# A change to a kernel

A Trainium2 kernel in Tile for eight cores. Each change is traced through the code before it is run; then its result is given, and at the end why.

## The inputs

From the reference program:

~~~python
D_MODEL = 2048
BATCH = 1
SEQ = 512
DEPTH = 1
CHUNK = 64
Q_BLOCK = 128
SB_HEADS = 8
SB_HEAD_DIM = 128
D_SB = SB_HEADS * SB_HEAD_DIM
D_CONV = D_MODEL // 2
CONV_WIDTH = 31
D_FF = 4 * D_MODEL
EPS = 1e-6
IN_SPLITS = (D_SB, D_SB, D_SB, D_CONV, D_CONV, D_MODEL, D_MODEL)
D_IN = sum(IN_SPLITS)
kernel_name = "stickbreak_conformer_gated_hybrid"
_drawn_inputs = setup_float32
def setup_float32(seed: int = 0) -> dict:
    key = jax.random.key(0)
    ks = jax.random.split(key, 17)
    L = DEPTH
    nrm = lambda k, shape, fan_in: jax.random.normal(k, shape, jnp.float32) * (fan_in ** -0.5)
    gain = lambda k, shape: 1.0 + 0.02 * jax.random.normal(k, shape, jnp.float32)
    small = lambda k, shape: 0.02 * jax.random.normal(k, shape, jnp.float32)
    return {
        "x": jax.random.normal(ks[0], (BATCH, SEQ, D_MODEL), jnp.float32),
        "g_pre_mix": gain(ks[1], (L, D_MODEL)),
        "w_in": nrm(ks[2], (L, D_MODEL, D_IN), D_MODEL),
        "b_in": small(ks[3], (L, D_IN)),
        "w_dw": nrm(ks[4], (L, CONV_WIDTH, D_CONV), CONV_WIDTH),
        "b_dw": small(ks[5], (L, D_CONV)),
        "g_conv_ln": gain(ks[6], (L, D_CONV)),
        "b_conv_ln": small(ks[7], (L, D_CONV)),
        "w_sb_out": nrm(ks[8], (L, D_SB, D_MODEL), D_SB),
        "w_conv_out": nrm(ks[9], (L, D_CONV, D_MODEL), D_CONV),
        "w_o": nrm(ks[10], (L, D_MODEL, D_MODEL), D_MODEL),
        "g_post_mix": gain(ks[11], (L, D_MODEL)),
        "g_pre_mlp": gain(ks[12], (L, D_MODEL)),
        "w_up": nrm(ks[13], (L, D_MODEL, D_FF), D_MODEL),
        "w_down": nrm(ks[14], (L, D_FF, D_MODEL), D_FF),
        "g_post_mlp": gain(ks[15], (L, D_MODEL)),
    }
def setup_float32(seed=0):
    import zlib
    import numpy as np
    out = dict(_drawn_inputs(seed))
    spreads = {}
    factors = {'g_pre_mix': 2.985,
     'g_conv_ln': 15.006,
     'b_conv_ln': 15.854,
     'g_post_mix': 10.698,
     'g_pre_mlp': 42.163,
     'g_post_mlp': 55.548,
     'b_in': 4.075,
     'b_dw': 5.563}
    for name, (base, spread) in spreads.items():
        noise = np.random.default_rng([zlib.crc32(name.encode()), seed]).standard_normal(out[name].shape)
        drawn = base * np.exp(spread * noise) if base else spread * noise
        out[name] = __import__('jax').numpy.asarray(drawn.astype(out[name].dtype))
    for name, factor in factors.items():
        out[name] = (out[name] * factor).astype(out[name].dtype)
    return out
def setup_inputs():
    return {k: jnp.asarray(v).astype(jnp.bfloat16) for k, v in setup_float32(0).items()}
~~~

## The kernel

This version passes the check below. Parts that the changes do not touch are left out, as marked.

~~~python
from concourse import mybir
import concourse.bass as bass
from concourse.masks import make_identity, make_lower_triangular
AX = ("core_a", "core_b", "hbm")
def input_shard_spec():
    col = (None, None, AX)
    return {
        "x": (None, AX, None),
        "w_sb_out": col, "w_conv_out": col, "w_o": col, "w_up": col,
        "w_down": (None, AX, None), "w_dw": col,
        "b_dw": (None, AX), "g_conv_ln": (None, AX), "b_conv_ln": (None, AX),
    }
def kernel(tc, ins, outs):
    E = mybir.EngineType
    with tc.manual_schedule(engines={E.PE, E.DVE, E.Activation, E.Pool, E.SP}):
        body(tc, ins, outs[0])
def body(tc, ins, out):
    nc = tc.nc
    bf = mybir.dt.bfloat16
    f32 = mybir.dt.float32
    AF = mybir.ActivationFunctionType
    ALU = mybir.AluOpType
    AXX = mybir.AxisListType.X
    G = [list(range(8))]
    EPS = 1e-6
    ISQ = 1.0 / (128 ** 0.5)
    x, w_in, b_in = ins["x"], ins["w_in"], ins["b_in"]
    V, S, P, T, SP = nc.vector, nc.scalar, nc.gpsimd, nc.tensor, nc.sync
    with tc.sbuf_pool(name="sb", bufs=1) as sb, tc.sbuf_pool(name="tmp", bufs=3) as tmp, \
            tc.psum_pool(name="mm", bufs=6) as mm:
        cmA = tc.sbuf_pool(name="pA", bufs=1)
        pA = cmA.__enter__()
        def bank(name):
            return mm.tile([128, 512], f32, name=name, tag="mm")
        def bank2(name):
            return mm.tile([128, 512], f32, name=name, tag="m2", bufs=2)
        def tbank(name):
            return mm.tile([128, 1024], bf, name=name, tag="mm")
        def ev(name):
            return tmp.tile([128, 512], f32, name=name, tag="evac")
        def jb(name, n=512):
            return tmp.tile([128, n], bf, name=name, tag="jb", padded_shape=[128, 512]) if n != 512 else tmp.tile([128, 512], bf, name=name, tag="jb")
        xs = pA.tile([128, 8, 128], bf, name="xs")
        vg = pA.tile([16, 128], bf, name="vg")
        vrow = pA.tile([50, 128], bf, name="vrow")
        vdyn = pA.tile([13, 128], bf, name="vdyn")
        xh = x[0].rearrange("t (j h c) -> h t j c", h=2, c=256)
        xs4 = xs[:].rearrange("p (j i) c -> p j (i c)", i=2)
        def load_x(eng, h, j0, j1):
            eng.dma_start(out=xs4[64 * h:64 * h + 64, j0:j1], in_=xh[h, :, j0:j1])
# ... lines 51 to 56 left out
        ident = sb.tile([128, 128], bf, name="ident")
        make_identity(nc, ident[:])
        wba = sb.tile([128, 2, 16, 128], bf, name="wba", tag="W0")
        wkq = sb.tile([128, 2, 16, 128], bf, name="wkq", tag="W1")
        wv = pA.tile([128, 16, 128], bf, name="wv")
        wg = [sb.tile([128, 16, 256], bf, name=f"wg{i}", tag=f"W{2 + i}") for i in range(2)]
        def load_w(dst, base, width, j0, j1):
            SP.dma_start(out=dst[:, 2 * j0:2 * j1], in_=w_in[0, 256 * j0:256 * j1, bass.ds(pid * width + base, width)].rearrange("(k p) c -> p k c", p=128))
        def load_ba(j0, j1):
            load_w(wba[:, 0], 4096, 128, j0, j1)
            load_w(wba[:, 1], 3072, 128, j0, j1)
        def hold(ap):
            P.memset(ap, 0.0)
        wsc = sb.tile([128, 2, 8, 256], bf, name="wsc", tag="WSC")
        wo = sb.tile([128, 16, 256], bf, name="wo", tag="WO")
        load_ba(0, 2)
        S.dma_start(out=vrow[0:16], in_=ins["g_pre_mlp"][0].rearrange("(r c) -> r c", c=128))
        S.dma_start(out=vrow[19:50], in_=ins["w_dw"][0])
        S.dma_start(out=vrow[18:19], in_=ins["b_dw"][:])
        S.dma_start(out=vrow[16:17], in_=ins["g_conv_ln"][:])
        S.dma_start(out=vrow[17:18], in_=ins["b_conv_ln"][:])
# ... lines 78 to 101 left out
        def loads4():
            for g in range(2, 4):
                load_up(sb, g, True)
            for i, s_ in enumerate(("g_post_mlp", "g_post_mix")):
                SP.dma_start(out=g8[:, i], in_=ins[s_][0].rearrange("(b f) -> b f", b=8))
        wup = {}
        def load_up(pool, g, tag=None):
            w_ = pool.tile([128, 2, 1024], bf, name=f"wup{g}", tag=tag if isinstance(tag, str) else f"wup{g}")
            if tag:
                hold(w_[0:1, 0, 0:2])
            SP.dma_start(out=w_[:], in_=ins["w_up"][0, 256 * g:256 * g + 256].rearrange("(k p) c -> p k c", p=128))
            wup[g] = w_
        gpm = sb.tile([128, 256], bf, name="gpm")
        gpo = sb.tile([128, 256], bf, name="gpo")
        g8 = sb.tile([8, 2, 256], bf, name="g8")
        onesf = sb.tile([128, 128], f32, name="onesf")
        V.memset(onesf[:], 1.0)
        mh = sb.tile([128, 4], f32, name="mh")
        V.memset(mh[:], -0.5)
        onesb = sb.tile([128, 1], bf, name="onesb")
        V.memset(onesb[:], 1.0)
        inv2048 = sb.tile([8, 128], f32, name="inv2048")
        V.memset(inv2048[:], 1.0 / 2048)
        e4 = sb.tile([128, 1], f32, name="e4")
        V.memset(e4[:], 4 * EPS)
        negones = pA.tile([128, 128], bf, name="negones")
        V.memset(negones[:], -1.0)
        msk = pA.tile([128, 128], bf, name="msk")
        V.memset(msk[:], 1.0)
        eps1 = sb.tile([128, 1], f32, name="eps1")
        V.memset(eps1[:], EPS)
        up = pA.tile([128, 542], bf, name="up")
        V.memset(up[:, 0:30], 0.0)
        xT = sb.tile([128, 4, 8, 4, 64], bf, name="xT")
        xg0 = sb.tile([128, 2, 8, 2, 64], bf, name="xg0", tag="XG0")
        xg = [None] + [sb.tile([128, 8, 4, 64], bf, name=f"xg{i}", tag=f"XG{i}") for i in range(1, 4)]
        R = sb.tile([128, 512], f32, name="R")
        stc = pA.tile([128, 8, 8], f32, name="stc")
        og = [sb.tile([128, 8, 256], bf, name=f"og{i}", tag=f"X{i}") for i in range(2)]
        ug = [sb.tile([128, 8, 256], bf, name=f"ug{i}", tag=f"X{i + 2}") for i in range(2)]
        cm1 = tc.collective(replica_groups=G, shared_outs=[xT[:], xg0[:], R[:], stc[:], *[t[:] for t in xg[1:] + og + ug]], sems=12)
        cc = cm1.__enter__()
        def XG(k):
            return xg0[:, k // 2, :, k % 2] if k < 4 else xg[k // 4][:, :, k % 4]
        sel64 = pA.tile([128, 64], f32, name="sel64")
        V.tensor_tensor(sel64[:], ident[:, 0:64], ident[:, 64:128], ALU.add)
        vgt = sb.tile([128, 16], f32, name="vgt")
        vt = sb.tile([128, 50], f32, name="vt")
        vh = sb.tile([128, 50], f32, name="vh")
        vd = sb.tile([128, 13], f32, name="vd")
        vdh = sb.tile([128, 13], f32, name="vdh")
        ss = sb.tile([128, 4], f32, name="ss")
        xgo = pA.tile([128, 16, 64], bf, name="xgo")
        xTo = pA.tile([128, 16, 64], bf, name="xTo")
        xTg = pA.tile([128, 16, 64], bf, name="xTg")
        Ro = pA.tile([128, 64], f32, name="Ro")
        pb = bank("pb")
        pa = bank("pa")
        warm = bank("warm")
        def warmup(n):
            for _ in range(n):
                T.matmul(warm[:, 0:128], ident[:], ident[:], start=True, stop=True)
        def mm512(p_, w_, k, **kw):
            T.matmul(p_[:].rearrange("p (r s) -> p r s", r=8), w_, XG(k), **kw)
        def ba(k0, k1):
            for w, p_ in ((0, pb), (1, pa)):
                for k in range(k0, k1):
                    mm512(p_, wba[:, w, k], k, start=(k == 0), stop=(k == 15))
        tp4 = []
        def expand_x(j, h=None):
            src_ = tp4[0][:, j]
            dst = xgo[:, 4 * j:4 * j + 4].rearrange("p (h i) s -> p h i s", h=2)
            g_ = vgt[:, 4 * j:4 * j + 4].rearrange("p (h i) -> p h i", h=2)
            if h is None:
                V.tensor_tensor(dst, src_, g_.unsqueeze(3).to_broadcast([128, 2, 2, 64]), ALU.mult)
            else:
                V.tensor_tensor(dst[:, h], src_[:, h], g_[:, h].unsqueeze(2).to_broadcast([128, 2, 64]), ALU.mult)
        def send_xg(i):
            k0, k1 = ((0, 2), (2, 4), (4, 8), (8, 12), (12, 16))[i]
            dst = xg0[:, i] if i < 2 else xg[i - 1][:]
            dst = dst.rearrange("p r k s -> p r (k s)")
            incs = cc.remote_dma_broadcast_einops(dst, xgo[:, k0:k1].rearrange("p k s -> p (k s)"), remote_sem=cc.sems[i], repeat="R p f -> S p R f")
            xinc.append((cc.sems[i], incs, dst))
        def wait_xg(i):
            s_, n_, d_ = xinc[i]
            cc.wait_inc(s_, n_, acquire=[d_])
        def sumsq(i, j0, j1):
            junk = pA.tile([128, 768], bf, name="junk", tag="junk")
            xi = xs[:, j0:j1].rearrange("p j c -> p (j c)")
            V.scalar_tensor_tensor(junk[:, 0:128 * (j1 - j0)], xi, 1.0, xi, ALU.mult, ALU.mult, accum_out=ss[:, i:i + 1])
        def gmm(p_, i, ct, k0, k1):
            for k in range(k0, k1):
                mm512(p_, wg[i][:, k, 128 * ct:128 * ct + 128], k, start=(k == 0), stop=(k == 15))
# ... lines 195 to 213 left out
        D64 = pA.tile([128, 64], f32, name="D64")
# ... lines 215 to 218 left out
        selb = sb.tile([128, 1032], bf, name="selb")
        V.memset(selb[:], 0.0)
        sel16 = sb.tile([128, 16], f32, name="sel16")
        V.tensor_reduce(sel16[:], ident[:].rearrange("p (b a) -> p a b", b=8), axis=AXX, op=ALU.add)
        V.tensor_copy(selb[:].rearrange("p (b c) -> p b c", c=129)[:, :, 0:128].rearrange("p b (a e) -> p b a e", e=8)[:, :, :, 0], sel16[:].unsqueeze(1).to_broadcast([128, 8, 16]))
        sel8 = sb.tile([128, 16], f32, name="sel8")
        V.tensor_reduce(sel8[:], ident[:].rearrange("p (a b) -> p a b", b=8), axis=AXX, op=ALU.add)
        sel2 = sb.tile([128, 128], f32, name="sel2")
        V.tensor_copy(sel2[:].rearrange("p (a b) -> p a b", b=8), sel8[:].unsqueeze(2).to_broadcast([128, 16, 8]))
        rep8 = sb.tile([8, 16, 8], bf, name="rep8")
        V.tensor_copy(rep8[:], ident[0:8, 0:8].unsqueeze(1).to_broadcast([8, 16, 8]))
        perm = sb.tile([128, 16, 8], bf, name="perm")
        V.tensor_copy(perm[:], ident[:].rearrange("p (b a) -> p a b", b=8))
        wait_xg(0)
        ba(0, 2)
        wait_xg(1)
        ba(2, 4)
        pss = bank("pss")
        T.matmul(pss[:, 0:64], onesf[:], D64[:], start=True, stop=True)
        S.activation(Ro[:], pss[:, 0:64], AF.Ln, scale=1.0 / 2048, bias=eps1[:])
        S.activation(Ro[:], Ro[:], AF.Exp, scale=-0.5)
        inc_R = cc.remote_dma_broadcast_einops(R[:].rearrange("p (r s) -> p r s", r=8), Ro[:], remote_sem=cc.sems[5], repeat="R p f -> S p R f")
        loads2()
        S.activation(xTo[:].rearrange("p k s -> p (k s)"), tp[:], AF.Copy)
        S.preload_act_table_set("exp_and_others")
        g00, g01 = bank2("g00"), bank2("g01")
        gmm(g00, 0, 0, 0, 4)
        gmm(g01, 0, 1, 0, 4)
        wait_xg(2)
        ba(4, 8)
        gmm(g00, 0, 0, 4, 8)
        gmm(g01, 0, 1, 4, 8)
        wait_xg(3)
        ba(8, 12)
        vtp = tbank("vtp")
        T.transpose(vtp[:, 0:50], vrow[:], ident[0:50, 0:50])
        V.tensor_copy(vt[:], vtp[:, 0:50])
        V.tensor_scalar(vh[:], vt[:], 0.5, None, ALU.mult)
        for j in range(4):
            V.tensor_tensor(xTg[:, 4 * j:4 * j + 4].rearrange("p (h i) s -> p h i s", h=2), xTo[:, 4 * j:4 * j + 4].rearrange("p (i h) s -> p h i s", i=2),
                            vt[:, 4 * j:4 * j + 4].rearrange("p (h i) -> p h i", h=2).unsqueeze(3).to_broadcast([128, 2, 2, 64]), ALU.mult)
        P.affine_select(out=msk[:], in_=msk[:], compare_op=ALU.is_gt, fill=0.0, base=0, pattern=[[1, 128]], channel_multiplier=-1)
        negL = pA.tile([128, 128], bf, name="negL")
        make_lower_triangular(nc, negL[:], val=-1.0)
        negm = pA.tile([128, 128], bf, name="negm")
        make_lower_triangular(nc, negm[:], val=-1e30)
        xTinc = 0
        for c_ in range(4):
            xTinc += cc.remote_dma_broadcast_einops(xT[:, c_].rearrange("p r k s -> p r (k s)"), xTg[:, 4 * c_:4 * c_ + 4].rearrange("p k s -> p (k s)"), remote_sem=cc.sems[11], repeat="R p f -> S p R f")
        wait_xg(4)
        ba(12, 16)
        vdp = tbank("vdp")
        T.transpose(vdp[:, 0:13], vdyn[:], ident[0:13, 0:13])
        V.tensor_copy(vd[:], vdp[:, 0:13])
        V.tensor_scalar(vdh[:], vd[:], 0.5, None, ALU.mult)
        e16 = pA.tile([16, 8], bf, name="e16")
        V.tensor_tensor(e16[:], ident[0:16, 0:8], ident[0:16, 8:16], ALU.add)
        Esel = pA.tile([16, 8, 128], bf, name="Esel")
        V.tensor_copy(Esel[:], e16[:].unsqueeze(2).to_broadcast([16, 8, 128]))
        def kq(w, p_, ks):
            for k in ks:
                mm512(p_, wkq[:, w, k], k, start=(k == 0), stop=(k == 15))
        pk = bank("pk")
        kq(1, pk, range(16))
        cc.wait_inc(cc.sems[5], inc_R, acquire=[R[:]])
        tb = ev("tb")
        V.tensor_tensor(tb[:], pb[:], R[:], ALU.mult)
# ... lines 286 to 288 left out
        V.tensor_tensor(ta[:], pa[:], R[:], ALU.mult)
        ab = ev("ab")
        S.activation(ab[:], ta[:], AF.Identity, bias=vd[:, 3:4])
        V.scalar_tensor_tensor(up[:, 30:542], tht[:], 1.0, ab[:], ALU.add, ALU.mult)
        cs = [pA.tile([128, 512], f32, name=f"c{i}", tag=f"c{i}") for i in range(3)]
        c = pA.tile([128, 512], bf, name="c")
        P0 = 18
        def gate_tt(pg):
            tg = pA.tile([128, 512], f32, name="tg", tag="tg", bufs=2)
            V.tensor_tensor(tg[:], pg[:], R[:], ALU.mult)
            return tg
        def taps(s0, s1):
            for s in range(s0, s1):
                a_ = cs[2 * (s % 2)]
                if s == 1:
                    V.tensor_scalar(a_[:], up[:, s:s + 512], vh[:, 19 + s:20 + s], None, ALU.mult)
                else:
                    V.scalar_tensor_tensor(a_[:], up[:, s:s + 512], vh[:, 19 + s:20 + s], a_[:], ALU.mult, ALU.add)
        def ptap(s, first=False):
            if first:
                S.activation(cs[1][:], up[:, s:s + 512], AF.Copy, scale=vh[:, 19 + s:20 + s])
            else:
                pt = pA.tile([128, 512], f32, name="pt", tag="pt", bufs=3)
                S.activation(pt[:], up[:, s:s + 512], AF.Copy, scale=vh[:, 19 + s:20 + s])
                P.tensor_tensor(cs[1][:], cs[1][:], pt[:], ALU.add)
        ptap(P0, True)
        for s in range(P0 + 1, P0 + 4):
            ptap(s)
        V.tensor_scalar(cs[0][:], up[:, 30:542], vh[:, 49:50], vt[:, 18:19], ALU.mult, ALU.add)
        taps(0, 5)
        tk = ev("tk")
        V.tensor_tensor(tk[:], pk[:], R[:], ALU.mult)
        kT = pA.tile([128, 512], bf, name="kT")
        qT = pA.tile([128, 512], bf, name="qT")
        S.activation(kT[:], tk[:], AF.Identity, bias=vd[:, 1:2])
        bq = pA.tile([128, 1], f32, name="bq")
        V.tensor_scalar(bq[:], vd[:, 0:1], ISQ, None, ALU.mult)
        taps(5, 7)
        pq = bank("pq")
        kq(0, pq, range(16))
        gmm(g00, 0, 0, 8, 16)
        tq = ev("tq")
        V.tensor_tensor(tq[:], pq[:], R[:], ALU.mult)
        for s in range(P0 + 4, P0 + 6):
            ptap(s)
        S.activation(qT[:], tq[:], AF.Identity, scale=ISQ, bias=bq[:])
        for s in range(P0 + 6, P0 + 9):
            ptap(s)
        taps(7, 12)
        tg00 = gate_tt(g00)
        z = [None] * 4
        sps = [None] * 4
        for j in (3, 2, 1, 0):
            z[j] = bank(f"z{j}")
            n = 512 - 128 * j
            T.matmul(z[j][:, 0:n], kT[:, 128 * j:128 * j + 128], qT[:, 128 * j:512], start=True, stop=True)
        for j in (3, 2, 1, 0):
            n = 512 - 128 * j
            sps[j] = pA.tile([128, n], f32, name=f"sp{j}")
            S.activation(sps[j][:], z[j][:, 0:n], AF.Softplus)
        pv = bank("pv")
        for k in range(16):
            mm512(pv, wv[:, k], k, start=(k == 0), stop=(k == 15))
        gmm(g01, 0, 1, 8, 16)
        for j in (3, 2, 1, 0):
            V.tensor_tensor(sps[j][:, 0:128], sps[j][:, 0:128], msk[:], ALU.mult)
        his, los = [None] * 4, [None] * 4
        for j in (3, 2, 1, 0):
            his[j] = pA.tile([128, 512 - 128 * j], bf, name=f"hi{j}")
            S.activation(his[j][:], sps[j][:], AF.Copy)
        taps(12, 13)
        for j in (3, 2, 1, 0):
            los[j] = pA.tile([128, 512 - 128 * j], bf, name=f"lo{j}")
# ... lines 362 to 365 left out
        vT = pA.tile([128, 512], bf, name="vT")
        for s in range(P0 + 9, 30):
            ptap(s)
        S.activation(vT[:], tv[:], AF.Identity, bias=vd[:, 2:3])
        taps(13, P0)
        V.tensor_tensor(cs[0][:], cs[0][:], cs[2][:], ALU.add)
        V.tensor_tensor(c[:], cs[0][:], cs[1][:], ALU.add)
        def perm_(ap):
            return ap.rearrange("p (t r a) -> p r t a", t=4, r=8)
        def nat_(ap):
            return ap.rearrange("p (r t a) -> p r t a", t=4, r=8)
        th = [sb.tile([128, 2, 512], bf, name=f"th{i}") for i in range(2)]
        def gate(i, ct, mids={}):
            pg = bank2("pg")
            k0 = 0
            for k in sorted(mids):
                gmm(pg, i, ct, k0, k)
                mids[k]()
                k0 = k
            gmm(pg, i, ct, k0, 16)
            return pg
        def gate_act(i, ct, tg):
            S.activation(perm_(th[i][:, ct]), nat_(tg[:]), AF.Tanh, scale=0.5, bias=vdh[:, 5 + 2 * i + ct:6 + 2 * i + ct])
        if True:
            at = []
            for j in (3, 2, 1, 0):
                n = 512 - 128 * j
                T.matmul(z[j][:, 0:n], negL[:], hi[j][:], start=False, stop=False, skip_group_check=True)
                T.matmul(z[j][:, 0:n], negL[:], lo[j][:], start=False, stop=False, skip_group_check=True)
                for j2 in range(j + 1, 4):
# ... lines 396 to 401 left out
            vv = pA.tile([128, 4, 128], bf, name="vv")
            for t in range(4):
                T.transpose(pvv[:, 128 * t:128 * t + 128], vT[:, 128 * t:128 * t + 128], ident[:])
            for j in (3, 2, 1, 0):
                aj = pA.tile([128, 512 - 128 * j], bf, name=f"at{j}")
                S.activation(aj[:], z[j][:, 0:512 - 128 * j], AF.Exp)
                at.insert(0, aj)
            S.activation(vv[:].rearrange("p a b -> p (a b)"), pvv[:, 0:512], AF.Copy)
            gate_act(0, 0, tg00)
            pp = []
            def mid10():
                po = bank("po")
                for j in range(4):
                    T.matmul(po[:, 128 * j:512], vv[:, j], at[j][:], start=(j == 0), stop=(j == 3), skip_group_check=True)
                pp.append(po)
            def stat_mm():
                pst, pdg = bank("pst"), bank("pdg")
                for t in range(4):
                    ct_ = c[:, 128 * t:128 * t + 128]
                    T.matmul(pdg[:, 128 * t:128 * t + 128], ct_, ct_, start=True, stop=True)
                    T.matmul(pst[:, t:t + 1], ct_, onesb[:], start=True, stop=True)
                pp.extend((pst, pdg))
            g10 = gate(1, 0, {9: stat_mm, 11: mid10})
            pst, pdg, po = pp
            sts = pA.tile([128, 8], f32, name="sts")
            for t in range(4):
                jd = pA.tile([128, 128], f32, name="jd", tag="jd", bufs=2)
                V.scalar_tensor_tensor(jd[:], pdg[:, 128 * t:128 * t + 128], 1.0, ident[:], ALU.mult, ALU.mult, accum_out=sts[:, 4 + t:5 + t])
            V.tensor_copy(sts[:, 0:4], pst[:, 0:4])
            inc = cc.remote_dma_broadcast_einops(stc[:], sts[:], remote_sem=cc.sems[6], repeat="R p f -> S p R f")
            oT = pA.tile([128, 512], bf, name="oT")
            S.activation(perm_(oT[:]), nat_(po[:]), AF.Copy)
            inc_o = [cc.remote_dma_broadcast_einops(og[h][:], oT[:, 256 * h:256 * h + 256], remote_sem=cc.sems[7 + h], repeat="R p f -> S p R f") for h in range(2)]
            loads4()
            cc.wait_inc(cc.sems[6], inc, acquire=[stc[:]])
            tg01 = gate_tt(g01)
            gate_act(0, 1, tg01)
            tot = pA.tile([128, 8], f32, name="tot")
            V.tensor_reduce(tot[:], stc[:].rearrange("p r c -> p c r"), axis=AXX, op=ALU.add)
            V.tensor_scalar(tot[:], tot[:], 1.0 / 1024, None, ALU.mult)
            var = pA.tile([128, 4], f32, name="var")
            V.tensor_tensor(var[:], tot[:, 0:4], tot[:, 0:4], ALU.mult)
            V.tensor_tensor(var[:], tot[:, 4:8], var[:], ALU.subtract)
            V.tensor_scalar(var[:], var[:], 0.0, EPS, ALU.max, ALU.add)
            rm = pA.tile([128, 8], f32, name="rm")
            P.tensor_tensor(rm[:, 0:4], var[:], mh[:], ALU.pow)
            V.tensor_tensor(rm[:, 4:8], tot[:, 0:4], rm[:, 0:4], ALU.mult)
            rmb = pA.tile([128, 16], bf, name="rmb")
            V.tensor_copy(rmb[:, 0:8], rm[:])
            V.tensor_tensor(rmb[:, 8:16], rm[:], rmb[:, 0:8], ALU.subtract)
            rmT = pA.tile([16, 128], bf, name="rmT")
            def mid11():
                prm = tbank("prm")
                T.transpose(prm[0:16, 0:128], rmb[:], ident[:])
                V.tensor_copy(rmT[:], prm[0:16, 0:128])
            pr, pm = bank("pr"), bank("pm")
            def expand_mm():
                for i, p_ in enumerate((pr, pm)):
                    for t in range(4):
                        T.matmul(p_[:, 128 * t:128 * t + 128], Esel[:, 4 * i + t], rmT[:], start=True, stop=True)
            g11 = gate(1, 1, {10: mid11, 14: expand_mm})
            cn = pA.tile([128, 512], f32, name="cn", tag="c0")
            V.tensor_tensor(cn[:], c[:], pr[:], ALU.mult)
            V.tensor_tensor(cn[:], cn[:], pm[:], ALU.subtract)
            tcv = ev("tcv")
            S.activation(perm_(tcv[:]), nat_(cn[:]), AF.Tanh, scale=vh[:, 16:17], bias=vh[:, 17:18])
            cn2 = pA.tile([128, 512], f32, name="cn2", tag="c2")
            V.tensor_scalar(perm_(cn2[:]), nat_(cn[:]), vh[:, 16:17], vh[:, 17:18], ALU.mult, ALU.add)
            uo = pA.tile([128, 512], bf, name="uo")
            V.scalar_tensor_tensor(uo[:], tcv[:], 1.0, cn2[:], ALU.add, ALU.mult)
            inc_u = [cc.remote_dma_broadcast_einops(ug[h][:], uo[:, 256 * h:256 * h + 256], remote_sem=cc.sems[9 + h], repeat="R p f -> S p R f") for h in range(2)]
            tg10 = gate_tt(g10)
            gate_act(1, 0, tg10)
            tg11 = gate_tt(g11)
            gate_act(1, 1, tg11)
            cc.wait_inc(cc.sems[11], xTinc, acquire=[xT[:]])
            for h in range(2):
                cc.wait_inc(cc.sems[7 + h], inc_o[h], acquire=[og[h][:]])
            for h in range(2):
                cc.wait_inc(cc.sems[9 + h], inc_u[h], acquire=[ug[h][:]])
        cm1.__exit__(None, None, None)
        cmA.__exit__(None, None, None)
        cmB = tc.sbuf_pool(name="pB", bufs=1)
        pB = cmB.__enter__()
        def c_part(i, q, p_):
            gsrc = (og, ug)[i][q // 2]
            for ft in range(2):
                for k in range(8):
                    T.matmul(p_[:, 256 * i + 128 * ft:256 * i + 128 * ft + 128], wsc[:, i, k, 128 * ft:128 * ft + 128], gsrc[:, k, 128 * (q % 2):128 * (q % 2) + 128], start=(k == 0), stop=(k == 7))
            m_ = tmp.tile([128, 2, 128], f32, name="m_", tag="mq", bufs=6)
            V.scalar_tensor_tensor(m_[:], th[i][:, :, 128 * q:128 * q + 128], 1.0, p_[:, 256 * i:256 * i + 256].rearrange("p (a b) -> p a b", a=2), ALU.add, ALU.mult)
            return m_
        mg = [sb.tile([128, 8, 256], bf, name=f"mg{i}", tag=f"XG{i}") for i in range(4)]
        sty = [pB.tile([8, 128], f32, name=f"sty{i}") for i in range(4)]
        ygw = [sb.tile([128, 2, 8, 256], bf, name=f"yg{i}", tag=f"W{i}") for i in range(2)]
        yg = [ygw[q // 2][:, q % 2] for q in range(4)]
        cm2 = tc.collective(replica_groups=G, shared_outs=[*[m[:] for m in mg], *yg, *[t[:] for t in sty]], sems=12)
        cc = cm2.__enter__()
        if True:
            incs = []
            pcs = [bank("pc") for _ in range(4)]
            msb = [c_part(0, q, pcs[q]) for q in range(4)]
            for q in range(4):
                mcv = c_part(1, q, pcs[q])
                mo = jb("mo", 256)
                V.tensor_tensor(mo[:], msb[q][:].rearrange("p a b -> p (a b)"), mcv[:].rearrange("p a b -> p (a b)"), ALU.add)
                incs.append(cc.remote_dma_broadcast_einops(mg[q][:], mo[:], remote_sem=cc.sems[q], repeat="R p f -> S p R f"))
            gg = sb.tile([128, 2], f32, name="gg")
            V.tensor_tensor(gg[:], vd[:, 9:11], vd[:, 11:13], ALU.mult)
            incm = incs
        S.preload_act_table_set("natural_log_exp_and_others")
        yts, ry = [], []
        x1s = [sb.tile([128, 16, 256], bf, name="x10", tag="WSC")]
        def d_mm(q, py, ft, early=False):
            for k in range(16):
                if early and k == 4:
                    wait_y(0)
                    wait_y(1)
                    ry.append(ry_of(0))
                T.matmul(py[:, 128 * ft:128 * ft + 128], wo[:, k, 128 * ft:128 * ft + 128], mg[q][:, k // 2, 128 * (k % 2):128 * (k % 2) + 128], start=(k == 0), stop=(k == 15))
        def d_evac(q, py):
            yb = pB.tile([128, 256], bf, name=f"yb{q}")
            ysq = tmp.tile([128, 256], bf, name="ysq", tag="ja", padded_shape=[128, 512])
            S.activation(ysq[:], py[:, 0:256], AF.Square)
            V.tensor_copy(yb[:], py[:, 0:256])
            yo = jb("yo", 256)
            for ft in range(2):
                V.tensor_scalar(yo[:, 128 * ft:128 * ft + 128], yb[:, 128 * ft:128 * ft + 128], gg[:, ft:ft + 1], None, ALU.mult)
            yts.append(yb)
            return yo, ysq
        def d_stat(q, ysq):
            ps = bank2("psy")
            for ft in range(2):
                T.matmul(ps[0:1, 0:128], onesb[:], ysq[:, 128 * ft:128 * ft + 128], start=(ft == 0), stop=(ft == 1))
            sy = pB.tile([1, 128], f32, name=f"sy{q}")
            V.tensor_copy(sy[:], ps[0:1, 0:128])
            return sy
        def ry_of(h):
            pR = bank2("pR")
            for q in range(2):
                T.matmul(pR[:, 128 * q:128 * q + 128], inv2048[:], sty[2 * h + q][:], start=True, stop=True)
            Rf = pB.tile([128, 256], f32, name=f"Rf{h}")
            Ry = pB.tile([128, 256], bf, name=f"Ry{h}")
            S.activation(Rf[:], pR[:, 0:256], AF.Ln, bias=e4[:])
            S.activation(Ry[:], Rf[:], AF.Exp, scale=-0.5)
            return Ry
        def x1_group(h, g, Ry):
            ts_ = []
            for q in (2 * h, 2 * h + 1):
                o = 128 * (q % 2)
                t_ = tmp.tile([128, 4, 128], bf, name="t_", tag="jv", bufs=4)
                ts_.append(t_)
                V.tensor_tensor(t_[:], yg[q][:, 2 * g:2 * g + 2].rearrange("p r (a b) -> p (r a) b", a=2), Ry[:, o:o + 128].unsqueeze(1).to_broadcast([128, 4, 128]), ALU.mult)
            for q in (2 * h, 2 * h + 1):
                o = 128 * (q % 2)
                V.tensor_tensor(x1s[h][:, 4 * g:4 * g + 4, o:o + 128].rearrange("p k (r a) -> p k r a", r=8), ts_[q % 2][:].rearrange("p k (r a) -> p k r a", r=8), xT[:, g, :, :, 16 * q:16 * q + 16].rearrange("p r k a -> p k r a"), ALU.add)
        ff = pB.tile([128, 8, 512], bf, name="ff")
        def up_evac(h, m, pu):
            hs = slice(256 * h, 256 * h + 256)
            r_ = jb("r_")
            S.activation(r_[:], pu[:], AF.Relu)
            r3 = r_[:].rearrange("p (a b) -> p a b", a=2)
            V.tensor_tensor(ff[:, 2 * m:2 * m + 2, hs], r3, r3, ALU.mult)
        def up_mm(x1, pu, m, ks, q):
            for k in ks:
                T.matmul(pu[:, 256 * q:256 * q + 256], wup[k // 2][:, k % 2, 256 * m + 128 * q:256 * m + 128 * q + 128], x1[:, k], start=(k == 0 and q == 0), stop=(k == 15), skip_group_check=True)
        if True:
            incy, incs = [], []
            def send_stat(q):
                sy = d_stat(q, sqs[q])
                incs.append(cc.remote_dma_broadcast_einops(sty[q][:], sy[:], remote_sem=cc.sems[4 + 2 * q], repeat="R p f -> S (R p) f"))
            def wait_y(q):
                cc.wait_inc(cc.sems[4 + 2 * q], incs[q], acquire=[sty[q][:]])
                cc.wait_inc(cc.sems[5 + 2 * q], incy[q], acquire=[yg[q]])
            sqs = []
            for q in range(4):
                cc.wait_inc(cc.sems[q], incm[q], acquire=[mg[q][:]])
                py = bank("py")
                d_mm(q, py, 0, q == 3)
                if q:
                    send_stat(q - 1)
                if q == 3:
                    x1_group(0, 0, ry[0])
                d_mm(q, py, 1)
                yo, ysq = d_evac(q, py)
                sqs.append(ysq)
                incy.append(cc.remote_dma_broadcast_einops(yg[q], yo[:], remote_sem=cc.sems[5 + 2 * q], repeat="R p f -> S p R f"))
            x1_group(0, 1, ry[0])
            x1s.append(sb.tile([128, 16, 256], bf, name="x11", tag="WO"))
        pus = [bank(f"pu{m}") for m in range(4)]
        for k in range(12):
            if k == 1:
                send_stat(3)
                x1_group(0, 2, ry[0])
                x1_group(0, 3, ry[0])
                for i in (3, 0, 1, 2):
                    load_up(sb, {3: 4, 0: 5, 1: 6, 2: 7}[i], f"XG{i}")
                wdn = []
                for b in range(4):
                    w_ = sb.tile([128, 8, 512], bf, name=f"wdn{b}", tag=f"W{(2, 3, 0, 1)[b]}")
                    SP.dma_start(out=w_[:], in_=ins["w_down"][0, :, 512 * b:512 * b + 512].rearrange("(k p) c -> p k c", p=128))
                    wdn.append(w_)
                xown = sb.tile([128, 4, 256], bf, name="xown")
                SP.dma_start(out=xown[:], in_=x[0].rearrange("(t a) (b f) -> (a b) t f", t=4, b=8))
# ... lines 606 to 620 left out
        fr = [pB.tile([128, 8, 256] if i < 3 else [128, 2048], bf, name=f"fr{i}") for i in range(4)]
        orc = [sb.tile([128, 8, 256], bf, name=f"orc{i}", tag=f"X{i}") for i in range(4)]
        ytr = pB.tile([128, 4, 256], bf, name="ytr")
        with tc.collective(replica_groups=G, shared_outs=[*[f[:] for f in fr], *[o[:] for o in orc], ytr[:]], sems=14) as cc:
            ytinc = 0
            for t in range(4):
                ptb = tbank("ptb")
                for ft in range(2):
                    T.transpose(ptb[:, 128 * ft:128 * ft + 128], yts[t][:, 128 * ft:128 * ft + 128], ident[:])
                yt = tmp.tile([128, 256], bf, name="yt", tag="ja", padded_shape=[128, 512])
                S.activation(yt[:], ptb[:, 0:256], AF.Copy)
                ytinc += cc.remote_dma_broadcast_einops(ytr[:, t], yt[:], remote_sem=cc.sems[8], rearrange="R (S a) f -> S (R a) f")
            fincs = {}
            fos = {}
            def down_mm(pf, t, k, c0, c1):
                T.matmul(pf[:, 0:c1 - c0], ff[:, k, 128 * t:128 * t + 128], wdn[c0 // 512][:, k, c0 % 512:c0 % 512 + c1 - c0], start=(k == 0), stop=(k == 7))
            def down_b(t, b, mid=None):
                pf = bank("pf")
                for k in range(8):
                    if mid and k == 4:
                        mid()
                    down_mm(pf, t, k, 512 * b, 512 * b + 512)
                if b == 0:
                    fos[t] = pB.tile([128, 2048], bf, name="fo", tag="fo", bufs=2)
                fo = fos[t][:, 512 * b:512 * b + 512]
                if b % 2 and t == 3:
                    V.tensor_copy(fo, pf[:])
                else:
                    S.activation(fo, pf[:], AF.Copy)
                if t < 3:
                    if b == 3:
                        fincs[t] = cc.remote_dma_broadcast_einops(fr[t][:], fos[t][:].rearrange("p (b f) -> p b f", b=8), remote_sem=cc.sems[2 * t], rearrange="R (S a) b f -> S (a b) R f")
                else:
                    fincs[(t, b)] = cc.remote_dma_broadcast_einops(fr[t][:, 512 * b:512 * b + 512], fo, remote_sem=cc.sems[(6, 9, 10)[b]], rearrange="R (S a) f -> S (R a) f")
            prs = {}
            def fin_wait(t, b=None):
                if b is None:
                    cc.wait_inc(cc.sems[2 * t], fincs[t], acquire=[fr[t][:]])
                else:
                    c0, c1 = ((0, 512), (512, 1024), (1024, 1536), (1536, 1792), (1792, 2048))[b]
                    cc.wait_inc(cc.sems[(6, 9, 10, 11, 13)[b]], fincs[(t, b)], acquire=[fr[t][:, c0:c1]])
            def fin_sel(t, bs):
                if 0 in bs:
                    prs[t] = bank2("pr_")
                for b in bs:
                    T.matmul(prs[t][:, 0:256], selb[:, 128 * b:128 * b + 128], fr[t][:, 256 * b:256 * b + 256], start=(b == 0), stop=(b == 7))
            def fin_red(t):
                f4 = pB.tile([128, 4, 256], f32, name="f4", tag="f4")
                V.tensor_tensor(f4[:], fr[t][:, 0:4], fr[t][:, 4:8], ALU.add)
                V.tensor_tensor(f4[:, 0:2], f4[:, 0:2], f4[:, 2:4], ALU.add)
                prs[t] = pB.tile([128, 256], f32, name="f1", tag="f1", bufs=2)
                V.tensor_tensor(prs[t][:], f4[:, 0], f4[:, 1], ALU.add)
            fgs, s1s = {}, {}
            def fin_sq(t):
                s1s[t] = pB.tile([128, 1], f32, name=f"s1{t}")
                jk2 = pB.tile([128, 256], f32, name="jk2", tag="jk2")
                S.activation(jk2[:], prs[t][:, 0:256], AF.Square, accum_out=s1s[t][:])
                fgs[t] = pB.tile([128, 256], f32, name="fg", tag="fg", bufs=2)
                V.tensor_tensor(fgs[t][:], prs[t][:, 0:256], gpm[:], ALU.mult)
            def fin_out(t, halves):
                ps1 = bank2("ps1")
                T.matmul(ps1[:, 0:1], sel2[:], s1s[t][:], start=True, stop=True)
                r1 = pB.tile([128, 1], f32, name=f"r1{t}")
                S.activation(r1[:], ps1[:, 0:1], AF.Ln, scale=1.0 / 2048, bias=e1[:, t:t + 1])
                S.activation(r1[:], r1[:], AF.Exp, scale=-0.5)
                oo = pB.tile([128, 256], bf, name="oo", tag="oo", bufs=2)
# ... lines 687 to 693 left out
            def fin_store(t, incs, eng=SP):
                n = 128 // len(incs)
                for i, inc in enumerate(incs):
                    ps = slice(n * i, n * i + n)
                    cc.wait_inc(cc.sems[2 * t + 1 if i == 0 else 12], inc, acquire=[orc[t][ps]])
                    eng.dma_start(out=out[0].rearrange("(r t a) (b f) -> t (a b) r f", r=8, t=4, b=8)[t, ps], in_=orc[t][ps])
            for b in range(4):
                down_b(0, b)
            cc.wait_inc(cc.sems[8], ytinc, acquire=[ytr[:]])
            x1o = pB.tile([128, 4, 256], f32, name="x1o")
            sq4 = pB.tile([128, 8], f32, name="sq4")
            jk = pB.tile([128, 256], f32, name="jk", tag="jk2")
# ... lines 706 to 721 left out
            ry = pB.tile([128, 4], f32, name="ry")
# ... lines 723 to 730 left out
            e1 = pB.tile([128, 4], f32, name="e1")
# ... lines 732 to 788 left out
~~~

## The check

Each version is built for the chip and then run in the instruction-level simulator with its race detector on. The run must end, and the outputs must be finite and agree with the reference within bounds. A version can fail by a data race, a semaphore race, a deadlock, NaN or inf, wrong values, a read of memory that it has not written, or a refusal by the build. The simulator fills memory that was never written with NaN and refuses most reads of bytes that still belong to an earlier tile. Tile gives a tile its slot at its first write; tiles of one tag take their slots in the order in which the code first writes them, while other ready work may be reordered; a deadlock over slots is found when the kernel is built.

## Change 1, to the kernel above

~~~diff
--- before.py
+++ after.py
@@ -163,8 +163,10 @@
                 T.matmul(warm[:, 0:128], ident[:], ident[:], start=True, stop=True)
         def mm512(p_, w_, k, **kw):
             T.matmul(p_[:].rearrange("p (r s) -> p r s", r=8), w_, XG(k), **kw)
-        def ba(k0, k1):
+        def ba(k0, k1, ws=(0, 1)):
             for w, p_ in ((0, pb), (1, pa)):
+                if w not in ws:
+                    continue
                 for k in range(k0, k1):
                     mm512(p_, wba[:, w, k], k, start=(k == 0), stop=(k == 15))
         tp4 = []
@@ -229,6 +231,10 @@
         V.tensor_copy(rep8[:], ident[0:8, 0:8].unsqueeze(1).to_broadcast([8, 16, 8]))
         perm = sb.tile([128, 16, 8], bf, name="perm")
         V.tensor_copy(perm[:], ident[:].rearrange("p (b a) -> p a b", b=8))
+        e16 = pA.tile([16, 8], bf, name="e16")
+        V.tensor_tensor(e16[:], ident[0:16, 0:8], ident[0:16, 8:16], ALU.add)
+        Esel = pA.tile([16, 8, 128], bf, name="Esel")
+        V.tensor_copy(Esel[:], e16[:].unsqueeze(2).to_broadcast([16, 8, 128]))
         wait_xg(0)
         ba(0, 2)
         wait_xg(1)
@@ -254,32 +260,23 @@
         T.transpose(vtp[:, 0:50], vrow[:], ident[0:50, 0:50])
         V.tensor_copy(vt[:], vtp[:, 0:50])
         V.tensor_scalar(vh[:], vt[:], 0.5, None, ALU.mult)
-        for j in range(4):
+        def xtg(j):
             V.tensor_tensor(xTg[:, 4 * j:4 * j + 4].rearrange("p (h i) s -> p h i s", h=2), xTo[:, 4 * j:4 * j + 4].rearrange("p (i h) s -> p h i s", i=2),
                             vt[:, 4 * j:4 * j + 4].rearrange("p (h i) -> p h i", h=2).unsqueeze(3).to_broadcast([128, 2, 2, 64]), ALU.mult)
+        xtg(0)
+        xtg(1)
         P.affine_select(out=msk[:], in_=msk[:], compare_op=ALU.is_gt, fill=0.0, base=0, pattern=[[1, 128]], channel_multiplier=-1)
         negL = pA.tile([128, 128], bf, name="negL")
         make_lower_triangular(nc, negL[:], val=-1.0)
         negm = pA.tile([128, 128], bf, name="negm")
         make_lower_triangular(nc, negm[:], val=-1e30)
-        xTinc = 0
-        for c_ in range(4):
-            xTinc += cc.remote_dma_broadcast_einops(xT[:, c_].rearrange("p r k s -> p r (k s)"), xTg[:, 4 * c_:4 * c_ + 4].rearrange("p k s -> p (k s)"), remote_sem=cc.sems[11], repeat="R p f -> S p R f")
         wait_xg(4)
-        ba(12, 16)
+        ba(12, 16, (0,))
         vdp = tbank("vdp")
         T.transpose(vdp[:, 0:13], vdyn[:], ident[0:13, 0:13])
+        ba(12, 16, (1,))
         V.tensor_copy(vd[:], vdp[:, 0:13])
         V.tensor_scalar(vdh[:], vd[:], 0.5, None, ALU.mult)
-        e16 = pA.tile([16, 8], bf, name="e16")
-        V.tensor_tensor(e16[:], ident[0:16, 0:8], ident[0:16, 8:16], ALU.add)
-        Esel = pA.tile([16, 8, 128], bf, name="Esel")
-        V.tensor_copy(Esel[:], e16[:].unsqueeze(2).to_broadcast([16, 8, 128]))
-        def kq(w, p_, ks):
-            for k in ks:
-                mm512(p_, wkq[:, w, k], k, start=(k == 0), stop=(k == 15))
-        pk = bank("pk")
-        kq(1, pk, range(16))
         cc.wait_inc(cc.sems[5], inc_R, acquire=[R[:]])
         tb = ev("tb")
         V.tensor_tensor(tb[:], pb[:], R[:], ALU.mult)
@@ -289,7 +286,13 @@
         V.tensor_tensor(ta[:], pa[:], R[:], ALU.mult)
         ab = ev("ab")
         S.activation(ab[:], ta[:], AF.Identity, bias=vd[:, 3:4])
+        xtg(2)
         V.scalar_tensor_tensor(up[:, 30:542], tht[:], 1.0, ab[:], ALU.add, ALU.mult)
+        def kq(w, p_, ks):
+            for k in ks:
+                mm512(p_, wkq[:, w, k], k, start=(k == 0), stop=(k == 15))
+        pk = bank("pk")
+        kq(1, pk, range(16))
         cs = [pA.tile([128, 512], f32, name=f"c{i}", tag=f"c{i}") for i in range(3)]
         c = pA.tile([128, 512], bf, name="c")
         P0 = 18
@@ -315,7 +318,12 @@
         for s in range(P0 + 1, P0 + 4):
             ptap(s)
         V.tensor_scalar(cs[0][:], up[:, 30:542], vh[:, 49:50], vt[:, 18:19], ALU.mult, ALU.add)
-        taps(0, 5)
+        taps(0, 1)
+        xtg(3)
+        xTinc = 0
+        for c_ in range(4):
+            xTinc += cc.remote_dma_broadcast_einops(xT[:, c_].rearrange("p r k s -> p r (k s)"), xTg[:, 4 * c_:4 * c_ + 4].rearrange("p k s -> p (k s)"), remote_sem=cc.sems[11], repeat="R p f -> S p R f")
+        taps(1, 5)
         tk = ev("tk")
         V.tensor_tensor(tk[:], pk[:], R[:], ALU.mult)
         kT = pA.tile([128, 512], bf, name="kT")
@@ -327,6 +335,7 @@
         pq = bank("pq")
         kq(0, pq, range(16))
         gmm(g00, 0, 0, 8, 16)
+        gmm(g01, 0, 1, 8, 10)
         tq = ev("tq")
         V.tensor_tensor(tq[:], pq[:], R[:], ALU.mult)
         for s in range(P0 + 4, P0 + 6):
@@ -349,7 +358,7 @@
         pv = bank("pv")
         for k in range(16):
             mm512(pv, wv[:, k], k, start=(k == 0), stop=(k == 15))
-        gmm(g01, 0, 1, 8, 16)
+        gmm(g01, 0, 1, 10, 16)
         for j in (3, 2, 1, 0):
             V.tensor_tensor(sps[j][:, 0:128], sps[j][:, 0:128], msk[:], ALU.mult)
         his, los = [None] * 4, [None] * 4
@@ -374,7 +383,7 @@
             return ap.rearrange("p (t r a) -> p r t a", t=4, r=8)
         def nat_(ap):
             return ap.rearrange("p (r t a) -> p r t a", t=4, r=8)
-        th = [sb.tile([128, 2, 512], bf, name=f"th{i}") for i in range(2)]
+        th = [sb.tile([128, 2, 512], bf, name=f"th{i}", tag=f"TH{i}") for i in range(2)]
         def gate(i, ct, mids={}):
             pg = bank2("pg")
             k0 = 0
@@ -421,13 +430,13 @@
                     T.matmul(pdg[:, 128 * t:128 * t + 128], ct_, ct_, start=True, stop=True)
                     T.matmul(pst[:, t:t + 1], ct_, onesb[:], start=True, stop=True)
                 pp.extend((pst, pdg))
-            g10 = gate(1, 0, {9: stat_mm, 11: mid10})
+            g10 = gate(1, 0, {8: stat_mm, 10: mid10})
             pst, pdg, po = pp
             sts = pA.tile([128, 8], f32, name="sts")
             for t in range(4):
                 jd = pA.tile([128, 128], f32, name="jd", tag="jd", bufs=2)
-                V.scalar_tensor_tensor(jd[:], pdg[:, 128 * t:128 * t + 128], 1.0, ident[:], ALU.mult, ALU.mult, accum_out=sts[:, 4 + t:5 + t])
-            V.tensor_copy(sts[:, 0:4], pst[:, 0:4])
+                V.scalar_tensor_tensor(jd[:], pdg[:, 128 * t:128 * t + 128], 1.0 / 1024, ident[:], ALU.mult, ALU.mult, accum_out=sts[:, 4 + t:5 + t])
+            V.tensor_scalar(sts[:, 0:4], pst[:, 0:4], 1.0 / 1024, None, ALU.mult)
             inc = cc.remote_dma_broadcast_einops(stc[:], sts[:], remote_sem=cc.sems[6], repeat="R p f -> S p R f")
             oT = pA.tile([128, 512], bf, name="oT")
             S.activation(perm_(oT[:]), nat_(po[:]), AF.Copy)
@@ -438,7 +447,6 @@
             gate_act(0, 1, tg01)
             tot = pA.tile([128, 8], f32, name="tot")
             V.tensor_reduce(tot[:], stc[:].rearrange("p r c -> p c r"), axis=AXX, op=ALU.add)
-            V.tensor_scalar(tot[:], tot[:], 1.0 / 1024, None, ALU.mult)
             var = pA.tile([128, 4], f32, name="var")
             V.tensor_tensor(var[:], tot[:, 0:4], tot[:, 0:4], ALU.mult)
             V.tensor_tensor(var[:], tot[:, 4:8], var[:], ALU.subtract)
@@ -459,7 +467,7 @@
                 for i, p_ in enumerate((pr, pm)):
                     for t in range(4):
                         T.matmul(p_[:, 128 * t:128 * t + 128], Esel[:, 4 * i + t], rmT[:], start=True, stop=True)
-            g11 = gate(1, 1, {10: mid11, 14: expand_mm})
+            g11 = gate(1, 1, {9: mid11, 12: expand_mm})
             cn = pA.tile([128, 512], f32, name="cn", tag="c0")
             V.tensor_tensor(cn[:], c[:], pr[:], ALU.mult)
             V.tensor_tensor(cn[:], cn[:], pm[:], ALU.subtract)
@@ -512,12 +520,10 @@
         S.preload_act_table_set("natural_log_exp_and_others")
         yts, ry = [], []
         x1s = [sb.tile([128, 16, 256], bf, name="x10", tag="WSC")]
-        def d_mm(q, py, ft, early=False):
+        def d_mm(q, py, ft, mids={}):
             for k in range(16):
-                if early and k == 4:
-                    wait_y(0)
-                    wait_y(1)
-                    ry.append(ry_of(0))
+                if k in mids:
+                    mids[k]()
                 T.matmul(py[:, 128 * ft:128 * ft + 128], wo[:, k, 128 * ft:128 * ft + 128], mg[q][:, k // 2, 128 * (k % 2):128 * (k % 2) + 128], start=(k == 0), stop=(k == 15))
         def d_evac(q, py):
             yb = pB.tile([128, 256], bf, name=f"yb{q}")
@@ -573,13 +579,20 @@
             def wait_y(q):
                 cc.wait_inc(cc.sems[4 + 2 * q], incs[q], acquire=[sty[q][:]])
                 cc.wait_inc(cc.sems[5 + 2 * q], incy[q], acquire=[yg[q]])
+            def first_ry():
+                wait_y(0)
+                wait_y(1)
+                ry.append(ry_of(0))
             sqs = []
             for q in range(4):
                 cc.wait_inc(cc.sems[q], incm[q], acquire=[mg[q][:]])
                 py = bank("py")
-                d_mm(q, py, 0, q == 3)
+                mids = {}
                 if q:
-                    send_stat(q - 1)
+                    mids[10] = lambda: send_stat(q - 1)
+                if q == 3:
+                    mids[6] = first_ry
+                d_mm(q, py, 0, mids)
                 if q == 3:
                     x1_group(0, 0, ry[0])
                 d_mm(q, py, 1)
@@ -588,6 +601,12 @@
                 incy.append(cc.remote_dma_broadcast_einops(yg[q], yo[:], remote_sem=cc.sems[5 + 2 * q], repeat="R p f -> S p R f"))
             x1_group(0, 1, ry[0])
             x1s.append(sb.tile([128, 16, 256], bf, name="x11", tag="WO"))
+        ptb3 = tbank("ptb3")
+        for t in range(3):
+            for ft in range(2):
+                T.transpose(ptb3[:, 256 * t + 128 * ft:256 * t + 128 * ft + 128], yts[t][:, 128 * ft:128 * ft + 128], ident[:])
+        yt4 = sb.tile([128, 4, 256], bf, name="yt4", tag="TH0")
+        S.activation(yt4[:, 0:3].rearrange("p t f -> p (t f)"), ptb3[:, 0:768], AF.Copy)
         pus = [bank(f"pu{m}") for m in range(4)]
         for k in range(12):
             if k == 1:
@@ -624,12 +643,12 @@
         with tc.collective(replica_groups=G, shared_outs=[*[f[:] for f in fr], *[o[:] for o in orc], ytr[:]], sems=14) as cc:
             ytinc = 0
             for t in range(4):
-                ptb = tbank("ptb")
-                for ft in range(2):
-                    T.transpose(ptb[:, 128 * ft:128 * ft + 128], yts[t][:, 128 * ft:128 * ft + 128], ident[:])
-                yt = tmp.tile([128, 256], bf, name="yt", tag="ja", padded_shape=[128, 512])
-                S.activation(yt[:], ptb[:, 0:256], AF.Copy)
-                ytinc += cc.remote_dma_broadcast_einops(ytr[:, t], yt[:], remote_sem=cc.sems[8], rearrange="R (S a) f -> S (R a) f")
+                if t == 3:
+                    ptb = tbank("ptb")
+                    for ft in range(2):
+                        T.transpose(ptb[:, 128 * ft:128 * ft + 128], yts[t][:, 128 * ft:128 * ft + 128], ident[:])
+                    S.activation(yt4[:, 3], ptb[:, 0:256], AF.Copy)
+                ytinc += cc.remote_dma_broadcast_einops(ytr[:, t], yt4[:, t], remote_sem=cc.sems[8], rearrange="R (S a) f -> S (R a) f")
             fincs = {}
             fos = {}
             def down_mm(pf, t, k, c0, c1):
@@ -637,7 +656,7 @@
             def down_b(t, b, mid=None):
                 pf = bank("pf")
                 for k in range(8):
-                    if mid and k == 4:
+                    if mid and k == 7:
                         mid()
                     down_mm(pf, t, k, 512 * b, 512 * b + 512)
                 if b == 0:
~~~

### Trace

1. The hunks, in the diff's order.
 - `ba` gains `ws`, which selects `pb` or `pa`.
 - `e16` and `Esel` move ahead of `wait_xg(0)`.
 - The `xTg` loop becomes `xtg(j)`: 0 and 1 stay, 2 and 3 move later, and the four `xT` sends on `cc.sems[11]` follow `xtg(3)`.
 - The `vdp` transpose moves between the `pb` and `pa` halves of `ba(12, 16)`; `kq(1, pk, ...)` moves after `up`.
 - `taps(0, 5)` splits at 1; `gmm(g01, 0, 1, 8, 16)` splits at 10.
 - `th` gets tags `TH0`/`TH1`.
 - `gate` mids become 8/10 and 9/12; the 1/1024 factor moves from `tot` to `sts`.
 - `d_mm` takes `mids`; `first_ry` runs at k=6 and `send_stat` at k=10.
 - `ptb3` (tag `mm`) and `yt4` (tag `TH0`) are new; `yt` on tag `ja` goes.
 - `down_b` calls `mid` at k=7.

2. `ba`: does each group still cover k=0..15 once? With the default `ws`, k=0..11 runs for both weights. Then `(0,)` gives pb k=12..15 and `(1,)` gives pa k=12..15. `start` fires only at k=0, `stop` at k=15. The `vdp` transpose between them clears written-bits only in its own bank, as the Trainium skill's PSUM page describes the zero region, and two live tiles hold different banks. `pa` therefore keeps its sum.

3. Can `vdp` wait on a slot that needs the moved `pa` matmuls? The reader of `pa` is the `ta` multiply, which V issues after `V.tensor_copy(vd[:], vdp...)` in both versions. If `vdp` needed the slot of `pb` or `pa`, the old text would already have had V behind itself. The slot has to come from an earlier tile, such as `warm`, `pss` or `vtp`, whose readers do not need pa's k=12..15. `pk` remains the next `mm` tile after `vdp`, so first-write order is unchanged.

4. `Esel`: its sources are `e16` and `ident`. `ident` is written at the top by `make_identity` and is already read by V just above for `rep8` and `perm`. Both tiles have their own pA storage and the same shapes, so the bytes are unchanged, and `expand_mm` reads far later.

5. `xtg`: who writes each `xTg` quarter before its send? xtg(0) writes columns 0..3, xtg(1) 4..7, xtg(2) 8..11, xtg(3) 12..15. Inputs are `vt` (V, earlier) and `xTo` (scalar engine, earlier). All four calls precede the send loop in the text, and Tile tracks each write before the DMA read. `xTinc` starts at 0 and adds four increments; the only wait on sems[11] still comes at the end of the section, in front of `cm1.__exit__`. The first printed reads of `xT` are in `x1_group`, after that wait.

6. Can the later sends hang? They need xtg(3), which V reaches after `up`, the `cs[0]` start and `taps(0, 1)`. Those need `pb`, `pa`, `R` and `tht`, none of which depends on `xT`. The wait on R moved ahead of `kq` in the text, but R's send comes from `Ro`, built from `pss`, before either. No core's R depends on another core's `pk`.

7. `taps(0, 1)` then `taps(1, 5)`: s=0 adds into `cs[0]`, initialised on the line above; s=1 writes `cs[2]` with `tensor_scalar`; s=2..4 accumulate. It is the same sequence as before.

8. `g01` split: k=0..7 earlier, then 8 and 9, then 10..15. XG(8) and XG(9) live in `xg[2]`, covered by `wait_xg(3)`; 12..15 are covered by `wait_xg(4)`. No `start` recurs, and `g01` keeps its m2 bank until `tg01`.

9. The statistics: `(pdg * 1/1024) * ident` summed gives the diagonal over 1024, and `pst` is scaled alike. `tot` sums eight cores of 128 channels, so it holds the mean and the mean square directly. `var` and `rm` then see the same quantities. Each of these V instructions has one PSUM tensor input, with `ident` in SBUF, so the PSUM limit holds.

10. `gate(1, 0, {8: stat_mm, 10: mid10})`: gmm 0..8, stat_mm, 8..10, mid10, 10..16. `pp` fills as pst, pdg, po, matching the unpack. `c`, `vv` and `at` come from V, Pool and scalar work written earlier, none needing g10. For g11: 0..9, mid11, 9..12, expand_mm, 12..16; `rmT` is written by mid11 before expand_mm reads it.

11. `d_mm` mids: does the lambda bind a wrong q? It is called inside the same iteration, so at q=1, 2, 3 it sends statistics 0, 1, 2. At q=3, k=6 runs `first_ry` when `incs` holds entries 0 and 1 and `incy` holds 0..2; `wait_y(0)` and `wait_y(1)` index safely. `ry[0]` exists before `x1_group(0, 0, ry[0])`. m2 order is psy0, psy1, pR, psy2, as before. Those matmuls land in m2 banks, so `py` stays intact. The awaited sends precede on every core, so no circle across cores forms.

12. `yt4` on `TH0`: could it overlay live `th[0]`? Sizes are 2·512·2 = 2048 bytes and 4·256·2 = 2048 bytes. The last readers of `th[0]` are the `c_part(0, q)` instructions on V, all written earlier. The scalar engine's first write of `yt4` takes the slot only after those, and they depend on nothing later.

13. `ptb3`: transposes for t=0, 1, 2 write columns 0..767 of a 1024-column bf16 tile, one 2 KiB bank. Each is a bf16 output of even length at a 4-byte boundary, so the skill's paired-word rule for transposes holds. `yts[0..2]` were written by V in `d_evac`. The Copy reads exactly 0..767. In `mm` order the tiles are pc×4, py0..py3, ptb3, pu0..pu3; with six slots ptb3 follows pc2 and pu3 follows py2 in rotation, all with earlier readers. `ptb3` frees on the Copy, which sits before any `up_evac` on the scalar engine.

14. Sends of `yt4`: t=0..2 read parts written before the loop; at t=3 the scalar engine writes `yt4[:, 3]` before its send. That write is disjoint from the bytes the first three DMAs read. Each `yt4[:, t]` is [128, 256], the shape of the old `yt`. `ytinc` still sums four sends on sems[8].

15. `down_b` with `mid` at k=7: k=0..6, mid, k=7. `pf` already holds its bank, and `mid` still precedes the evacuation of `pf`. The later callers, any that pass `mid` among them, are left out (as are parts of `fin_out`); what is printed shows only a shift by three matmuls on one in-order engine.

16. Weighing: no printed line opens a race, an unmet wait or a changed value. The riskiest new access is `yt4` on the storage of `th[0]`; it is closed by the `V.scalar_tensor_tensor(m_[:], th[i]...` reads, which all precede and gate the first write. The remaining doubt lies in unseen lines around the PSUM rotation and `mid`. A pass is forecast.

Verdict before the run: it passes the check (chance of passing: 91 in 100).

### Result

The version passed the check.

## Why change 1 passed

A near version read memory that it had not written, or went out of bounds:

~~~text
concourse.bass_interp.WorkerFailure: Worker process crashed during simulation: 1 (exit code 1), 7 (exit code 1)
Worker 1 raised RuntimeError: Attempt to read data for sbuf tensor xTg_197 (id: 50) accessed memory that's uninitialized
(The other workers' errors are in this exception's `raised`, and on stderr.)
~~~

From that version to this one:

~~~diff
--- before.py
+++ after.py
@@ -318,10 +318,10 @@
         for s in range(P0 + 1, P0 + 4):
             ptap(s)
+        V.tensor_scalar(cs[0][:], up[:, 30:542], vh[:, 49:50], vt[:, 18:19], ALU.mult, ALU.add)
+        taps(0, 1)
+        xtg(3)
         xTinc = 0
         for c_ in range(4):
             xTinc += cc.remote_dma_broadcast_einops(xT[:, c_].rearrange("p r k s -> p r (k s)"), xTg[:, 4 * c_:4 * c_ + 4].rearrange("p k s -> p (k s)"), remote_sem=cc.sems[11], repeat="R p f -> S p R f")
-        V.tensor_scalar(cs[0][:], up[:, 30:542], vh[:, 49:50], vt[:, 18:19], ALU.mult, ALU.add)
-        taps(0, 1)
-        xtg(3)
         taps(1, 5)
         tk = ev("tk")
~~~

The place most easily broken is the order of the four `xtg` calls against the four `xT` sends. The old loop filled all sixteen k-slots of `xTg` before any send. Now `xtg(0)` and `xtg(1)` stay early, `xtg(2)` sits before the `up` write, and `xtg(3)` follows `taps(0, 1)`. Each send reads `xTg[:, 4 * c_:4 * c_ + 4]`, so the send with `c_` = 3 reads slots 12 to 15, which only `xtg(3)` writes. In this version `xtg(3)` stands above `xTinc = 0` and the loop, so Tile records that write before the DMA's read and makes the send depend on it.

The near version put the loop above `xtg(3)`. Dependencies follow the order in which the code writes accesses, so the last send had no earlier write of its quarter to wait for, and the later write became only a write after a read. Its message names `xTg_197` and uninitialized memory; the quarter read is slots 12 to 15, since the other three were already written above the loop. The rule comes from Tile's tracking of accesses and from the message.

On the receiving side, `cc.wait_inc(cc.sems[11], xTinc, acquire=[xT[:]])` still stands after the sends and before the first printed read of `xT`.

On a chip. No chip run of this version is shown, and a pass in the simulator leaves that open.

The trace in hindsight. The forecast was right. Step 5 decided it: it ran the four quarters of `xTg` and placed all four calls before the send loop, which is exactly what the near version lacked. Steps 3 and 13 argued about the reuse of `mm` slots without the left-out tiles in view, so their slot claims are partly inference; the run settles that the build and simulator accept them. Step 15 rested on left-out callers of `down_b`, and the pass settles that the move to k=7 is harmless in the simulator. Step 12's reuse of `TH0` is likewise accepted.

To carry over. When a loop that fills a buffer is split into separate calls and sends of its slices are moved among them, check for each slice that its write stands above its send in the code, since Tile orders a read only behind writes already traced.
